# A change to a kernel

A Trainium2 kernel in raw Bass. Each change is traced through the code before it is run; then its result is given, and at the end why.

## The inputs

From the reference program:

~~~python
D_MODEL = 1024
BATCH = 1
SEQ = 256
DEPTH = 2
GRID_W = 64
CTX_LEN = 256
EPS = 1e-6
N_MOD = 6
HEAD_DIM = 64
N_Q_HEADS = 8
N_KV_HEADS = 2
Q_PER_KV = N_Q_HEADS // N_KV_HEADS
WINDOW = 128
ATTN_BLOCK = 128
BAND = 3 * ATTN_BLOCK
ROPE_BASE = 10000.0
FNET_GROUPS = 4
FNET_GROUP_DIM = 128
FNET_WIDTH = FNET_GROUPS * FNET_GROUP_DIM
HYENA_WIDTH = 512
HYENA_ORDER = 2
SHORT_CONV = 3
FILTER_EMB = 33
FILTER_BANDS = (FILTER_EMB - 1) // 2
FILTER_HIDDEN = 64
DECAY_TARGET = 1e-2
FAST_DECAY_PCT = 0.3
SLOW_DECAY_PCT = 1.5
ATTN_WIDTH = N_Q_HEADS * HEAD_DIM
KV_WIDTH = N_KV_HEADS * HEAD_DIM
N_BRANCHES = 3
Q_OFF = 0
K_OFF = Q_OFF + ATTN_WIDTH
V_OFF = K_OFF + KV_WIDTH
F_OFF = V_OFF + KV_WIDTH
H_OFF = F_OFF + FNET_WIDTH
G_OFF = H_OFF + (HYENA_ORDER + 1) * HYENA_WIDTH
IN_WIDTH = G_OFF + N_BRANCHES * D_MODEL
N_EXPERTS = 16
N_GROUPS = 4
EXPERTS_PER_GROUP = N_EXPERTS // N_GROUPS
TOP_K = 2
EXPERT_FF = 1024
EXPERT_BLOCK = 128
~~~

The reference program's inputs, by name, type and shape:

~~~text
x: float32 [1, 256, 1024]
c: float32 [1, 1024]
ctx: float32 [1, 256, 1024]
c_ctx: float32 [1024]
w_mod: float32 [2, 1024, 6144]
b_mod: float32 [2, 6144]
norm_mix: float32 [2, 1024]
norm_ffn: float32 [2, 1024]
w_in: float32 [2, 1024, 5888]
attn_sink: float32 [2, 8]
conv_w: float32 [2, 3, 1536]
conv_b: float32 [2, 1536]
filt_w1: float32 [2, 33, 64]
filt_b1: float32 [2, 64]
filt_freq: float32 [2, 64]
filt_w2: float32 [2, 64, 64]
filt_b2: float32 [2, 64]
filt_w3: float32 [2, 64, 2048]
hyena_bias: float32 [2, 2, 512]
w_branch_attn: float32 [2, 512, 1024]
w_branch_fnet: float32 [2, 512, 1024]
w_branch_hyena: float32 [2, 512, 1024]
w_out: float32 [2, 1024, 1024]
w_router: float32 [1024, 16]
b_router: float32 [16]
w_exp_gate: float32 [2, 16, 1024, 1024]
w_exp_up: float32 [2, 16, 1024, 1024]
w_exp_down: float32 [2, 16, 1024, 1024]
norm_final: float32 [1024]
~~~

## The kernel

This version passes the check below. Parts that the changes do not touch are left out, as marked.

~~~python
from contextlib import ExitStack
import concourse.bass as bass
from concourse import mybir
F32 = mybir.dt.float32
F32R = mybir.dt.float32r
I32 = mybir.dt.int32
ALU = mybir.AluOpType
ACT = mybir.ActivationFunctionType
AX = mybir.AxisListType
P = 128
D = 1024
KB = D // P
SEQ = 256
DEPTH = 2
HD = 64
# ... lines 16 to 19 left out
HY = 512
CH = 512
# ... lines 22 to 27 stand in the diff
ROWS_PER_PART = 64
OVER_BLOCKS = [3, 1]
# ... lines 30 to 38 left out
C_EXP = C_MASK + 2 * 512
C_END = C_EXP + 64
# ... lines 41 to 44 left out
    T = tokens_of(l)
    S = list(range(len(T) // 2))
# ... lines 47 to 91 left out
    for br in range(3):
# ... lines 93 to 110 left out
    return out
def filter_jobs(l, g):
# ... lines 113 to 129 stand in the diff
    taker = dict(jobs)
    DONE = {n: i + 1 for i, n in enumerate(order)}
    TAKEN, seen = {}, {"act": 0, "dve": 0}
    for n in order:
        seen[taker[n]] += 1
        TAKEN[n] = seen[taker[n]]
    def w_in(l, name, n, cols):
# ... lines 137 to 146 stand in the diff
        last = tokens_of(l)[-1]
        for c in ("v", "x1", "x2", "q", "kv", "f"):
            mix.append((("in", l, c), w_in(l, c, 0, 256 if c == "kv" else CH), ("in", l, c, 3 if c == "kv" else last)))
        for br, (g, wb) in enumerate((("ga", "w_branch_attn"), ("gf", "w_branch_fnet"), ("gh", "w_branch_hyena"))):
# ... lines 151 to 153 left out
        for n in range(2):
            mix.append((("o", l, n), A["w_out"][l, :, n * CH:(n + 1) * CH].rearrange("(k p) n -> p k n", p=P),
                        ("o", l, n, last)))
    slot_at, loads, base_loads, n_mix = {}, [0] * N_RAW, [], 0
# ... lines 158 to 171 stand in the diff
        def sb(name, shape, dt=F32):
            return ctx.enter_context(nc.sbuf_tensor(name, shape, dt))
        def sem(name):
            return ctx.enter_context(nc.semaphore(name))
        bank = [ctx.enter_context(nc.psum_tensor(f"bank{i}", [P, 512], F32)) for i in range(8)]
        ring_at = -(-nc.sbuf_base // 32) * 32
        ring = sb("ring", [P, 6 * SLOT])
# ... lines 179 to 181 left out
        hT = sb("hT", [P, KB, 512])
        work_at = -(-nc.sbuf_base // 32) * 32
        work = sb("work", [P, 8192])
        mixed_at = -(-nc.sbuf_base // 32) * 32
        mixed = sb("mixed", [P, 7168])
        const = sb("const", [P, C_END])
# ... lines 188 to 203 left out
        spectra = lent(6144, 5120).rearrange("p (o b n) -> p o b n", o=2, b=5)
# ... lines 205 to 207 left out
        out_tmp = lent(7680, 512)
# ... lines 209 to 224 stand in the diff
        hrow = work[:, 6144:8192].rearrange("p (i n) -> p i n", i=2)
        four = work[:, 0:1280]
        S_buf = work[:, 0:1024].rearrange("p (i n) -> p i n", i=2)
        P_buf = work[:, 1024:2048].rearrange("p (i n) -> p i n", i=2)
        PT = work[:, 2048:3072].rearrange("p (i k n) -> p i k n", i=2, k=4)
# ... lines 230 to 239 left out
        qT = mixed[:, 0:2048].rearrange("p (j n) -> p j n", j=4)
# ... lines 241 to 243 left out
        yaT = mixed[:, 3072:5120].rearrange("p (j n) -> p j n", j=4)
# ... lines 245 to 250 left out
        hT_flat = hT[:, :, :].rearrange("p k n -> p (k n)")
# ... lines 252 to 254 left out
        def parts(name, shape, at):
            return nc.alloc_sbuf_tensor_at(name, shape, F32R, offset=at)
        w_hi = parts("w_hi", [P, N_SPLIT, HALF], ring_at + 4 * M)
        w_lo = parts("w_lo", [P, N_SPLIT, HALF], ring_at + 4 * (M + N_SPLIT * HALF))
        hexpT_hi = parts("hexpT_hi", [P, 2, KB, P], hT_at)
# ... lines 260 to 265 stand in the diff
        m_lo = parts("m_lo", [P, 2 * SLOT], ring_at)
        hT_hi = parts("hT_hi", [P, KB, 512], hT_at)
        hT_lo = parts("hT_lo", [P, 4, KB, P], x_at)
        branch_hi = parts("branch_hi", [P, 4, 512], ring_at + 4 * (M + 4096))
        branch_lo = [parts(f"branch_lo{br}", [P, 4, 512], mixed_at + 4 * at) for br, at in enumerate((3072, 5120, 0))]
# ... lines 271 to 277 stand in the diff
        fcol = sb("fcol", [64, DEPTH, 3])
# ... lines 279 to 284 left out
        idx_tok = sb("idx_tok", [P, 2, 4], I32)
# ... lines 286 to 295 stand in the diff
        hp_dram = nc.dram_tensor("hp_dram", (DEPTH * 2, SEQ + 2, 3 * HY), F32, kind="Internal").ap()
        ys_dram = nc.dram_tensor("ys_dram", (P * NE, D), F32, kind="Internal").ap()
# ... lines 298 to 303 left out
        const_loaded = sem("const_loaded")
# ... lines 305 to 312 stand in the diff
        dve_step = sem("dve_step")
        act_step = sem("act_step")
        mod_stored = sem("mod_stored")
        zero_ready = sem("zero_ready")
        zero_stored = sem("zero_stored")
        ab_loaded = sem("ab_loaded")
        g_loaded = sem("g_loaded")
# ... lines 320 to 324 left out
        filt_loaded = sem("filt_loaded")
# ... lines 326 to 332 stand in the diff
        split_hi = sem("split_hi")
        split_lo = sem("split_lo")
        split_used = sem("split_used")
# ... lines 336 to 379 left out
        over = [{n: sem(f"over{l}_{n}") for n in ("w", "idx", "xs", "xt", "xe", "gu", "s", "h", "ht", "he", "d", "ys",
                                                  "st", "got", "pace")} for l in range(DEPTH)]
        ctx.enter_context(nc.allow_non_contiguous_dma(reason="small vectors laid along the partitions"))
# ... lines 383 to 389 stand in the diff
                return w[l, e, :, n * CH:(n + 1) * CH].rearrange("(k p) n -> p k n", p=P)
            return w[l, bass.ds(e, 1), :, n * CH:(n + 1) * CH].rearrange("o (k p) n -> p (o k) n", p=P)
# ... lines 392 to 398 left out
        def quarter(key, q):
            cols = 256 if key[0] == "in" and key[2] == "kv" else CH
            at = slot_at[key][0] * SLOT + q * 2 * cols
            return slice(at, at + 2 * cols), 2 * cols
# ... lines 403 to 419 left out
        def _(sp):
            owner = [None] * N_RAW
            def wait_place(i):
                if owner[i] is not None:
                    sp.wait_ge(owner[i][0], owner[i][1])
            def conv_loads(l, c):
                T = tokens_of(l)
                i = 3 * T_BEFORE[l] + c * len(T)
                for b in range(2):
                    sp.wait_ge(hp_stored[b], 16 * (i + len(T)) // 2)
# ... lines 430 to 436 stand in the diff
                    .then_inc(convw_loaded, 16)
                for tb in T:
                    if i >= 2:
                        sp.wait_ge(conv_done, i - 1)
                    for j in range(3):
                        r = (tb % 2) * P + j
# ... lines 443 to 448 stand in the diff
                while n < until:
                    key, src, last = mix[n]
# ... lines 451 to 456 left out
                    for half in range(2):
                        wait_place(2 * s + half)
                        part = slice(half * k2, (half + 1) * k2)
                        sp.dma_start(dst[:, part, :], src[:, part, :]).then_inc(slot_loaded[2 * s + half], 16)
# ... lines 461 to 468 stand in the diff
                def load(e, p):
# ... lines 470 to 509 left out
            sp.wait_ge(final_ready, 2)
            sp.dma_start(out[0, P:2 * P, :], final_rows[:, 1, :]).then_inc(out_stored, 16)
            sp.wait_ge(out_stored, 32)
        @block.gpsimd
        def _(pool):
# ... lines 515 to 534 stand in the diff
            for r in (0, SEQ + 1):
                pool.dma_start(hp_dram[:, r, :], zeros).then_inc(zero_stored, 16)
# ... lines 537 to 561 stand in the diff
                if l > 0:
                    pool.dma_start(B_bc, rows_of(l, 0)).then_inc(ab_loaded, 16)
                    pool.dma_start(A_bc, rows_of(l, 1)).then_inc(ab_loaded, 16)
# ... lines 565 to 582 stand in the diff
                    pool.wait_ge(rows_ready, ROWS_AT[l, 1] + k + 1)
# ... lines 584 to 655 left out
        def _(act):
            took = [0]
            def take(name):
# ... lines 659 to 672 stand in the diff
                    ready(k)
                    if k >= 2:
                        act.wait_ge(squared, SQUARES[ph] + k - 1)
                    nc.scalar.activation(hrow[:, k % 2, :], x[:, tb, :], ACT.Square,
                                         accum_out=stat[:, 0, k:k + 1]).then_inc(squared, 1)
            def root(ph, nt):
                act.wait_ge(var_ready, ph + 1)
                nc.scalar.activation(stat[:, 2, 0:nt], stat[:, 1, 0:nt], ACT.Sqrt).then_inc(root_ready, 1)
            def split_high(key):
                c = SPLIT_NO[key]
# ... lines 683 to 689 stand in the diff
                            act.wait_ge(mm_done, DONE[SPLIT[c - 1][1]])
                    cols, n = quarter(key, q)
                    nc.scalar.activation(m_hi[:, q, 0:n], ring[:, cols], ACT.Copy).then_inc(split_hi, 1)
# ... lines 693 to 699 stand in the diff
                for tb in tbs:
# ... lines 701 to 705 left out
            def filter_step(l, g):
                if g < 2:
                    act.wait_ge(sin_in, 2 * l + g + 1)
                    nc.scalar.activation(hid[0:64, 2 + g, :], hid[0:64, 0, :], ACT.Sin).then_inc(sin_out, 1)
                if g in (2, 4):
                    o = g // 4
                    if o:
                        act.wait_ge(mm_done, DONE[("fn", l, 0)])
                    for d in range(2):
# ... lines 715 to 734 stand in the diff
                if l:
                    squares(2 * l, range(4), lambda k: act.wait_ge(combined, T_BEFORE[l - 1] + k + 1))
                    root(2 * l, 4)
                for tb in range(4):
                    for half in range(2):
                        high_parts(l, tb, half, ("hT", l, 0, tb, half), hT_high)
                i = 3 * T_BEFORE[l]
                for c, name in enumerate(("v", "x1", "x2")):
                    ahead = split_high(("in", l, ("x1", "x2", "q")[c]))
                    for _ in range(3):
                        next(ahead)
# ... lines 746 to 945 left out
        def _(dve):
            steps = [0]
            took = [0]
            def link(ins):
                steps[0] += 1
                ins.then_inc(dve_step, 1)
                dve.wait_ge(dve_step, steps[0])
            def take(name):
# ... lines 954 to 980 stand in the diff
                link(nc.vector.tensor_scalar(h1, h0, INV_2PI, MAGIC, ALU.mult, ALU.add))
# ... lines 982 to 987 left out
            def taps(l, o):
# ... lines 989 to 997 left out
                for tt in range(2):
                    link(TT(filt_pm[:, 0, tt, :], filt[:, 0, tt, :], filt[:, 1, tt, :], ALU.add))
                    ins = TT(filt_pm[:, 1, tt, :], filt[:, 0, tt, :], filt[:, 1, tt, :], ALU.subtract)
                    link(ins) if tt == 0 else ins.then_inc(pm_ready, 1)
                dve.wait_ge(pm_ready, 2 * l + o + 1)
            def tap_norm(l, o):
                b = take(("fn", l, o))
                nc.vector.reciprocal(rnorm, b[:, :]).then_inc(dve_took, 1)
# ... lines 1006 to 1012 stand in the diff
                    dve.wait_ge(dve_took, took[0])
            def filter_step(l, g):
                if g < 2:
                    hidden_layer(l, g)
                elif g == 2:
                    taps(l, 0)
                elif g in (3, 5):
                    tap_norm(l, g // 4)
                elif g == 4:
                    tap_spectra(l, 0)
                    taps(l, 1)
                else:
                    tap_spectra(l, 1)
            def inverse_rms(ph, tbs):
                nt = len(tbs)
                dve.wait_ge(squared, [4, 8, 12, 14, 16][ph])
                nc.vector.tensor_scalar(stat[:, 1, 0:nt], stat[:, 0, 0:nt], 1.0 / D, EPS, ALU.mult, ALU.add)\
                    .then_inc(var_ready, 1)
                dve.wait_ge(root_ready, ph + 1)
                link(nc.vector.reciprocal(stat[:, 3, 0:nt], stat[:, 2, 0:nt]))
                link(TT(stat[:, 4, 0:nt], stat[:, 3, 0:nt], stat[:, 3, 0:nt], ALU.mult))
                link(TT(stat[:, 4, 0:nt], stat[:, 4, 0:nt], stat[:, 1, 0:nt], ALU.mult))
                link(nc.vector.tensor_scalar(stat[:, 4, 0:nt], stat[:, 4, 0:nt], -0.5, 1.5, ALU.mult, ALU.add))
                link(TT(stat[:, 3, 0:nt], stat[:, 3, 0:nt], stat[:, 4, 0:nt], ALU.mult))
            def split_low(key):
                for q in range(4):
                    dve.wait_ge(split_hi, 4 * SPLIT_NO[key] + q + 1)
# ... lines 1040 to 1058 stand in the diff
                TT(lo[:, tb, 4 * half:4 * half + 4, :], b[:, :].rearrange("p (k n) -> p k n", k=4),
                   hT_hi[:, 4 * half:4 * half + 4, tb * P:(tb + 1) * P].bitcast(F32), ALU.subtract).then_inc(dve_took, 1)
            def low_rows(l, tb):
                if l and tb < 2:
                    dve.wait_ge(x_stored, 16 * (tb + 1))
                for half in range(2):
# ... lines 1065 to 1072 stand in the diff
                        dve.wait_ge(mm_done, DONE[("hT", l, p, tbs[k - 2], 1)])
                        if p == 1:
# ... lines 1075 to 1105 left out
            for l in range(DEPTH):
# ... lines 1107 to 1199 left out
                for o in range(2):
# ... lines 1201 to 1218 left out
                    for s in range(nt // 2):
                        for tt in range(2):
# ... lines 1221 to 1224 left out
                            TT(hy_tmp[:, tt, :], b[:, :], hy_tmp[:, tt, :], ALU.add).then_inc(dve_took, 1)
                            dve.wait_ge(dve_took, took[0])
# ... lines 1227 to 1242 stand in the diff
                        for tb in T:
# ... lines 1244 to 1450 left out
        def _(pe):
            at = [0]
# ... lines 1453 to 1486 stand in the diff
                    for tt in range(2):
                        b = begin("f3", l, o, d, tt)
                        mm(b[:, :], hid[0:64, 3, tt * P:(tt + 1) * P],
                           w3[:, (2 * o + d) * HY:(2 * o + d + 1) * HY], True, True).then_inc(mm_done, 1)
# ... lines 1491 to 1496 left out
            def tap_spectra(l, o):
                pe.wait_ge(pm_ready, 2 * l + o + 1)
                for k, (blk, sign) in enumerate(((FR0, 0), (FR1, 0), (FIZ, 1), (FI1, 1), (FRN, 0))):
                    b = begin("fk", l, o, k)
                    for tt in range(2):
                        ins = mm(b[:, :], dft[:, tt, blk, :], filt_pm[:, sign, tt, :], tt == 0, tt == 1)
# ... lines 1503 to 1509 stand in the diff
                    pe.wait_ge(sin_out, 2 * l + 1)
                    b = begin("fl", l, 2)
                    mm(b[0:64, 0:SEQ], w2, hid[0:64, 2, :], True, True).then_inc(mm_done, 1)
                elif g == 2:
                    taps(l, 0)
                elif g in (3, 5):
                    if l == 0 and g == 3:
                        pe.wait_ge(const_loaded, 16)
                    tap_norm(l, g // 4)
                elif g == 4:
                    tap_spectra(l, 0)
# ... lines 1521 to 1528 stand in the diff
                nt = len(T)
# ... lines 1530 to 1551 left out
                def project(key, names, tbs, lo=hT_lo, ready=None):
                    n0 = 4 * SPLIT_NO[key]
                    if ready is None:
                        banks = [begin(*n) for n in names]
                        for q in range(4):
# ... lines 1557 to 1562 stand in the diff
                        b = begin(*name)
                        for q in range(4):
                            pe.wait_ge(split_lo, n0 + q + 1)
# ... lines 1566 to 1653 left out
                for br in range(3):
# ... lines 1655 to 1657 left out
                    for n in range(2):
                        banks = [begin("b", l, br, n, tb) for tb in T]
                        for q in range(4):
# ... lines 1661 to 1664 left out
                            for b, tb in zip(banks, T):
# ... lines 1666 to 1668 left out
                                ins = mm(b[:, :], tl, wh, False, q == 3)
                                if q == 3:
# ... lines 1671 to 1676 stand in the diff
                        b = begin("mT", l, tb, half)
# ... lines 1678 to 1694 left out
                for k in range(nt):
                    ins = mm(b[:, 64:64 + NE], ones, sel[:, k, :], k == 0, k == nt - 1)
# ... lines 1697 to 1702 stand in the diff
                        pe.wait_ge(xs_loaded[par], 8 * Lb + 16 * (e // 2 + 1))
# ... lines 1704 to 1799 left out
    const = np.zeros((128, C_END), f32)
# ... lines 1801 to 1837 left out
    scale = 1.0 / math.sqrt(256 * 128)
# ... lines 1839 to 1847 left out
    feats = np.concatenate([tt[:, None], np.cos(arg), -np.sin(arg)], -1).T
    deltas = np.abs(np.linspace(math.log(1e-2) / 1.5, math.log(1e-2) / 0.3, 512, dtype=f32))
    dec = np.exp(-tt[:, None] * deltas)
    decay = np.zeros((128, 3, 512), f32)
    decay[:, 0], decay[:, 1], decay[:, 2] = dec[:128], dec[128:], dec[:128]
    decay[0, 2] = 0.0
# ... lines 1854 to 1874 left out
~~~

## The check

Each version is built for the chip and then run in the instruction-level simulator with its race detector on. The run must end, and the outputs must be finite and agree with the reference within bounds. A version can fail by a data race, a semaphore race, a deadlock, NaN or inf, wrong values, a read of memory that it has not written, or a refusal by the build. The simulator fills memory that was never written with NaN and refuses most reads of bytes that still belong to an earlier tile. The race detector takes semaphore waits and drains, with what follows from them, as order. Queue order serves between TensorE's matmuls and transposes, except in the row-tile case below; on another engine it does not order a compute instruction's write after an earlier compute instruction's read, whatever the distance. It also counts as data races, when nothing orders them, two engines on one PSUM bank and 32-partition quadrant, reads included; two matmuls from different row tiles of one tiling mode into one bank and quadrant; and two Pool instructions in which different Q7 cores both read or both write the same 16 partitions, the cores being counted from each operand's start partition. A wait on an engine's compute instruction covers its earlier compute instructions. Most reads of SBUF or PSUM bytes last written under another tensor's name are refused, padding included.

## Change 1, to the kernel above

~~~diff
--- before.py
+++ after.py
@@ -22,6 +22,9 @@
 SLOT = KB * CH
 HALF = SLOT // 2
 N_RAW, N_SPLIT = 6, 3
+N_BANK = 7
+MOD_BANK = 7
+UNIT = 4 * CH
 PER_EXPERT = 12
 PER_LAYER = PER_EXPERT * NE
 W_OFF = {"q": 0, "kv": 512, "f": 768, "v": 1280, "x1": 1792, "x2": 2304, "ga": 2816, "gf": 3840, "gh": 4864}
@@ -113,17 +116,21 @@
     taps = [[("f3", l, o, d, tt) for d in range(2) for tt in range(2)] for o in range(2)]
     spec = [[("fk", l, o, b) for b in range(5)] for o in range(2)]
     return [[("fl", l, 1)], [("fl", l, 2)], taps[0], [("fn", l, 0)], spec[0] + taps[1], [("fn", l, 1)], spec[1]][g]
-FILTER_AFTER = [[1, 2, 3, 5, 6, 8, 9], [2, 3, 4, 5, 6, 7, 8]]
-OPENING = []
-for _l in range(DEPTH):
-    for _c in range(12):
-        OPENING.append(("mod", _l, _c))
-        if _c in FILTER_AFTER[_l]:
-            OPENING.append(("filter", _l, FILTER_AFTER[_l].index(_c)))
+GROUPS = [(l, part) for l in range(DEPTH) for part in range(3)]
+SCALE_ROWS = [(2, 3), (), (0, 1)]
+BIAS_LOADS = [4 + len(SCALE_ROWS[part]) for _, part in GROUPS]
+UNITS_BEFORE = [0, KB, 5 * KB, 6 * KB]
+RIDES = [{(br, "g", k): 1 for br in range(3) for k in range(8)}
+         | {(br, "b", k): 1 for br in range(3) for k in (1, 3, 5)[:3 if br < 2 else 2]},
+         {(k // 8, "g", k % 8): 1 for k in range(2, 24, 3)}]
+OPENING = [("filter", 0, 0), ("unit", 0), ("unit", 1), ("filter", 0, 1), ("unit", 2), ("unit", 3), ("filter", 0, 2),
+           ("filter", 0, 3), ("unit", 4), ("unit", 5), ("filter", 0, 4), ("unit", 6), ("unit", 7), ("group", 0),
+           ("filter", 0, 5), ("filter", 0, 6)] + [("filter", 1, g) for g in range(7)]
 def hybrid_kernel(nc, A, out):
     jobs = []
-    for kind, l, i in OPENING:
-        jobs += [(n, "dve") for n in ([(kind, l, i)] if kind == "mod" else filter_jobs(l, i))]
+    for kind, *what in OPENING:
+        if kind == "filter":
+            jobs += [(n, "dve") for n in filter_jobs(*what)]
     for l in range(DEPTH):
         jobs += plan_jobs(l)
     order = [n for n, _ in jobs]
@@ -137,10 +144,6 @@
         o = W_OFF[name] + n * CH
         return A["w_in"][l, :, o:o + cols].rearrange("(k p) n -> p k n", p=P)
     mix = []
-    for l in range(DEPTH):
-        for c in range(12):
-            mix.append((("mod", l, c), A["w_mod"][l, :, c * CH:(c + 1) * CH].rearrange("(p k) n -> p k n", p=P),
-                        ("mod", l, c)))
     layer_start = []
     for l in range(DEPTH):
         layer_start.append(len(mix))
@@ -158,14 +161,14 @@
     for l in range(DEPTH):
         until = layer_start[l + 1] if l + 1 < DEPTH else len(mix)
         for key, _, _ in mix[n_mix:until]:
-            s = n_mix % 2 if key[0] == "mod" else (n_mix - layer_start[l]) % 2
+            s = (n_mix - layer_start[l]) % 2
             loads[2 * s] += 1
             loads[2 * s + 1] += 1
             slot_at[key] = (s, 16 * loads[2 * s])
             n_mix += 1
         base_loads.append(list(loads))
         loads = [x + PER_LAYER // N_RAW for x in loads]
-    SPLIT = [(key, last) for key, _, last in mix if key[0] in ("mod", "in", "g", "b", "o")]
+    SPLIT = [(key, last) for key, _, last in mix if key[0] in ("in", "g", "b", "o")]
     SPLIT_NO = {key: i for i, (key, _) in enumerate(SPLIT)}
     ctx = ExitStack()
     with ctx:
@@ -209,16 +212,14 @@
         hid = lent(11264, 1024).rearrange("p (i n) -> p i n", i=4)
         pq = lent(11264, 1024).rearrange("p (i n) -> p i n", i=2)
         hy_bias = lent(11264, 1024).rearrange("p (o n) -> p o n", o=2)
-        x_flat = x[:, :, :].rearrange("p t n -> p (t n)")
-        w3 = x_flat[0:64, 0:2048]
-        w1 = x_flat[0:33, 2048:2112]
-        w2 = x_flat[0:64, 2112:2176]
-        feats = x_flat[0:33, 2304:2560]
-        decay = x_flat[:, 2560:4096].rearrange("p (i n) -> p i n", i=3)
-        mod_rows = [work[0:2, 0:6 * D], mixed[0:2, 0:6 * D]]
-        zeros = work[0:4, 6144:6144 + 3 * HY]
-        rnorm = mixed[:, 6144:6656]
-        norm_rows = hT[0:2, :, :].rearrange("p k n -> p (k n)").rearrange("p (l i n) -> p l i n", l=2, i=2)
+        w3 = mixed[0:64, 0:2048]
+        w1 = mixed[0:33, 2048:2112]
+        w2 = mixed[0:64, 2112:2176]
+        zero_i = mixed[:, 2176:2176 + ROWS_PER_PART].bitcast(I32)
+        feats = mixed[0:33, 2304:2560]
+        decay = mixed[:, 2560:4096].rearrange("p (i n) -> p i n", i=3)
+        rnorm = mixed[:, 4096:4608]
+        zeros = mixed[0:4, 5632:5632 + 3 * HY]
         A_bc = work[:, 0:2048].rearrange("p (s n) -> p s n", s=2)
         B_bc = work[:, 2048:4096].rearrange("p (s n) -> p s n", s=2)
         G_bc = work[:, 4096:6144].rearrange("p (s n) -> p s n", s=2)
@@ -260,6 +261,10 @@
         hexpT_lo = parts("hexpT_lo", [P, 2, KB, P], hT_at + 4 * 2048)
         xsT_hi = parts("xsT_hi", [P, 2, KB, P], mixed_at + 4 * 2048)
         xsT_lo = parts("xsT_lo", [P, 2, KB, P], work_at)
+        unit_first = [ring[:, 3 * HALF:4 * HALF], work[:, 0:UNIT], work[:, UNIT:2 * UNIT], work[:, 2 * UNIT:3 * UNIT],
+                      hT_flat[:, 0:UNIT], hT_flat[:, UNIT:2 * UNIT], ring[:, 4 * HALF:5 * HALF],
+                      ring[:, 5 * HALF:6 * HALF]]
+        unit_ride = [work[:, 6144:6144 + UNIT], work[:, 0:UNIT], work[:, UNIT:2 * UNIT]]
         final_w = mixed[:, 2048:3072]
         final_rows = mixed[:, 0:2048].rearrange("p (i n) -> p i n", i=2)
         m_hi = parts("m_hi", [P, 4, 2 * CH], ring_at + 4 * 2 * SLOT)
@@ -271,7 +276,6 @@
         mT_lo = parts("mT_lo", [P, 4, KB, P], ring_at + 4 * M)
         c_raw = sb("c_raw", [P, 2, KB])
         c_act = sb("c_act", [P, KB, 2])
-        c_both = parts("c_both", [P, KB, 64], mixed_at + 4 * 6656)
         wr = sb("wr", [P, KB, NE])
         br_bc = sb("br_bc", [P, NE])
         sink = sb("sink", [P, DEPTH, NH])
@@ -286,10 +290,9 @@
         tok_id = sb("tok_id", [P, 4], I32)
         idx_exp = sb("idx_exp", [P, NE], I32)
         idx_over = sb("idx_over", [P, 1], I32)
-        zero_i = work[:, 7680:7680 + ROWS_PER_PART].bitcast(I32)
         most = sb("most", [P, 1], I32)
         pace = fcol[:, 0, 0:2]
-        idx_beyond = c_act[:, 0:4, :].rearrange("p k s -> p (k s)").rearrange("p (i t) -> p i t", i=2).bitcast(I32)
+        idx_beyond = c_raw[:, 0, :].rearrange("p (i t) -> p i t", i=2).bitcast(I32)
         spec_dram = nc.dram_tensor("spec_dram", (DEPTH, P, 2 * 5 * HY), F32, kind="Internal").ap()
         x_dram = nc.dram_tensor("x_dram", (P * 2, D), F32, kind="Internal").ap()
         mod_dram = nc.dram_tensor("mod_dram", (DEPTH, 2, 6, D), F32, kind="Internal").ap()
@@ -305,8 +308,10 @@
         small_loaded = sem("small_loaded")
         c_loaded = sem("c_loaded")
         c_ready = sem("c_ready")
-        c_low = sem("c_low")
-        c_cleared = sem("c_cleared")
+        unit_loaded = [sem(f"unit_loaded{i}") for i in range(KB)]
+        unit_used = sem("unit_used")
+        mod_bias_loaded = sem("mod_bias_loaded")
+        mod_made = sem("mod_made")
         mm_done = sem("mm_done")
         act_took = sem("act_took")
         dve_took = sem("dve_took")
@@ -326,7 +331,7 @@
         four_loaded = sem("four_loaded")
         bias_loaded = sem("bias_loaded")
         sin_in = sem("sin_in")
-        spec_stored = sem("spec_stored")
+        spec_stored = [sem(f"spec_stored{i}") for i in range(2)]
         spec_loaded = sem("spec_loaded")
         x_loaded = sem("x_loaded")
         x_stored = sem("x_stored")
@@ -383,7 +388,18 @@
         block = ctx.enter_context(nc.Block())
         T_BEFORE = [0, 4]
         ROWS_AT = {(0, 0): 0, (0, 1): 4, (1, 0): 8, (1, 1): 12}
-        N_SMALL = 16 * 9
+        N_SMALL = 16 * 4
+        def group_stage(g):
+            at = 2048 if g else 4608
+            return mixed[:, at:at + CH], mixed[:, at + CH:at + 2 * CH]
+        def unit_at(u):
+            if u < KB:
+                return unit_first[u], unit_loaded[u], 16
+            b = (u - KB) % 3
+            return unit_ride[b], unit_loaded[b], 16 * ((u - KB) // 3 + 2)
+        def unit_src(u):
+            l, part = GROUPS[u // KB]
+            return A["w_mod"][l, :, part * UNIT:(part + 1) * UNIT].rearrange("(p k) n -> p k n", p=P)[:, u % KB, :]
         def expert_w(l, name, e, n):
             w = A[name]
             if isinstance(e, int):
@@ -430,7 +446,8 @@
                 if c > 0:
                     sp.wait_ge(conv_done, i)
                 elif l == 0:
-                    sp.wait_ge(mod_stored, 16 * DEPTH)
+                    sp.wait_ge(mod_stored, 64)
+                    sp.wait_ge(zero_stored, 64)
                 sp.dma_start(conv_w[:, 0:3, :], A["conv_w"][l, :, c * HY:(c + 1) * HY].partition_broadcast(P))\
                     .then_inc(convw_loaded, 16)
                 sp.dma_start(conv_w[:, 3, :], A["conv_b"][l, c * HY:(c + 1) * HY].partition_broadcast(P))\
@@ -443,6 +460,12 @@
                         sp.dma_start(stage[:, i % 2, j, :], hp_dram[2 * l + tb // 2, r:r + P, c * HY:(c + 1) * HY])\
                             .then_inc(stage_loaded[i % 2], 16)
                     i += 1
+            for u in range(KB):
+                dst, loaded, _ = unit_at(u)
+                sp.dma_start(dst, unit_src(u)).then_inc(loaded, 16)
+                if u == 3:
+                    sp.dma_start(const[:, :], A["k_const"]).then_inc(const_loaded, 16)
+            owner[3] = (unit_used, 1)
             n = 0
             for l in range(DEPTH):
                 until = layer_start[l + 1] if l + 1 < DEPTH else len(mix)
@@ -461,8 +484,6 @@
                         owner[2 * s + half] = (mm_done, DONE[last])
                     if key in SPLIT_NO and src.shape[-1] >= CH:
                         owner[2 * s] = (split_used, 3 * SPLIT_NO[key] + 2)
-                    if n == 1:
-                        sp.dma_start(const[:, :], A["k_const"]).then_inc(const_loaded, 16)
                     n += 1
                     if key[0] == "in" and key[2] in ("x2", "q", "kv"):
                         conv_loads(key[1], ("x2", "q", "kv").index(key[2]))
@@ -515,20 +536,47 @@
             def rows_of(l, j):
                 return mod_dram[l, :, j, :].partition_broadcast(P)
             small = [
-                (mod_rows[0], A["b_mod"][0].partition_broadcast(2)),
-                (mod_rows[1], A["b_mod"][1].partition_broadcast(2)),
-                (norm_rows[:, :, 0, :], A["norm_mix"].partition_broadcast(2)),
-                (norm_rows[:, :, 1, :], A["norm_ffn"].partition_broadcast(2)),
                 (wr[:, :, :], A["w_router"].rearrange("(k p) e -> p k e", p=P)),
                 (br_bc[:, :], A["b_router"].partition_broadcast(P)),
                 (sink[:, :, :], A["attn_sink"].partition_broadcast(P)),
                 (tok_id[:, :], A["k_tok"]),
-                (fcol[:, :, 0], A["filt_b1"].rearrange("l h -> h l")),
             ]
+            def filter_weights(l):
+                for dst, src in ((w1, A["filt_w1"][l]), (w2, A["filt_w2"][l]), (feats, A["k_feats"]), (w3, A["filt_w3"][l]),
+                                 (decay, A["k_decay"].rearrange("p (i n) -> p i n", i=3))):
+                    pool.dma_start(dst, src).then_inc(filt_loaded, 16)
+            def bias_rows(g):
+                l, part = GROUPS[g]
+                bias, scale = group_stage(g)
+                for j in range(4):
+                    c = 4 * part + j
+                    pool.dma_start(bias[32 * j:32 * j + 2, :], A["b_mod"][l, c * CH:(c + 1) * CH].partition_broadcast(2))\
+                        .then_inc(mod_bias_loaded, 16)
+                    if j in SCALE_ROWS[part]:
+                        norm_g = A["norm_ffn" if part else "norm_mix"][l, (c % 2) * CH:(c % 2 + 1) * CH]
+                        pool.dma_start(scale[32 * j:32 * j + 2, :], norm_g.partition_broadcast(2))\
+                            .then_inc(mod_bias_loaded, 16)
+            def store_group(g):
+                l, part = GROUPS[g]
+                pool.wait_ge(mod_made, 4 * (g + 1))
+                for j in range(4):
+                    c = 4 * part + j
+                    pool.dma_start(mod_dram[l, :, c // 2, (c % 2) * CH:(c % 2 + 1) * CH],
+                                   group_stage(g)[0][32 * j:32 * j + 2, :]).then_inc(mod_stored, 16)
+            def load_unit(u):
+                dst, loaded, _ = unit_at(u)
+                if u - KB >= 3:
+                    pool.wait_ge(unit_used, u - 2)
+                pool.dma_start(dst, unit_src(u)).then_inc(loaded, 16)
+            pool.dma_start(fcol[:, :, 0], A["filt_b1"].rearrange("l h -> h l")).then_inc(filt_loaded, 16)
+            pool.dma_start(fcol[:, :, 1], A["filt_freq"].rearrange("l h -> h l")).then_inc(filt_loaded, 16)
+            pool.dma_start(fcol[:, :, 2], A["filt_b2"].rearrange("l h -> h l")).then_inc(filt_loaded, 16)
+            filter_weights(0)
+            pool.dma_start(x[:, 0:2, :], A["x"][0].rearrange("(t p) n -> p t n", p=P)).then_inc(x_loaded, 16)
+            pool.dma_start(x[:, 2:4, :], A["ctx"][0].rearrange("(t p) n -> p t n", p=P)).then_inc(x_loaded, 16)
+            bias_rows(0)
             for dst, src in small:
                 pool.dma_start(dst, src).then_inc(small_loaded, 16)
-            pool.dma_start(fcol[:, :, 1], A["filt_freq"].rearrange("l h -> h l")).then_inc(filt_loaded, 16)
-            pool.dma_start(fcol[:, :, 2], A["filt_b2"].rearrange("l h -> h l")).then_inc(filt_loaded, 16)
             pool.memset(zeros, 0.0).then_inc(zero_ready, 1)
             pool.memset(zero_i, 0).then_inc(zero_ready, 1)
             pool.wait_ge(zero_ready, 2)
@@ -537,25 +585,17 @@
             for l in range(DEPTH):
                 pool.dma_start(row_tok_of[l].rearrange("(p m) o -> p (m o)", p=P), zero_i).then_inc(zero_stored, 16)
             pool.wait_ge(zero_stored, 16 * 4)
+            store_group(0)
+            pool.wait_ge(dve_took, TAKEN[("f3", 0, 1, 1, 1)])
+            filter_weights(1)
+            pool.wait_ge(mod_stored, 64)
+            pool.dma_start(B_bc, rows_of(0, 0)).then_inc(ab_loaded, 16)
+            pool.dma_start(A_bc, rows_of(0, 1)).then_inc(ab_loaded, 16)
             for l in range(DEPTH):
-                if l > 0:
-                    pool.wait_ge(dve_took, TAKEN[("f3", l - 1, 1, 1, 1)])
-                for dst, src in ((w1, A["filt_w1"][l]), (w2, A["filt_w2"][l]), (w3, A["filt_w3"][l]),
-                                 (feats, A["k_feats"]), (decay, A["k_decay"].rearrange("p (i n) -> p i n", i=3))):
-                    pool.dma_start(dst, src).then_inc(filt_loaded, 16)
-                if l == 1:
-                    pool.dma_start(B_bc, rows_of(0, 0)).then_inc(ab_loaded, 16)
-                    pool.dma_start(A_bc, rows_of(0, 1)).then_inc(ab_loaded, 16)
                 for o in range(2):
                     pool.wait_ge(dve_took, TAKEN[("fk", l, o, 4)])
                     pool.dma_start(spec_dram[l, :, o * 5 * HY:(o + 1) * 5 * HY],
-                                   spectra[:, o, :, :].rearrange("p b n -> p (b n)")).then_inc(spec_stored, 16)
-                if l == DEPTH - 1:
-                    pool.dma_start(x[:, 0:2, :], A["x"][0].rearrange("(t p) n -> p t n", p=P)).then_inc(x_loaded, 16)
-                    pool.dma_start(x[:, 2:4, :], A["ctx"][0].rearrange("(t p) n -> p t n", p=P)).then_inc(x_loaded, 16)
-                pool.wait_ge(dve_took, TAKEN[("mod", l, 11)])
-                pool.dma_start(mod_dram[l].rearrange("s j n -> s (j n)"), mod_rows[l]).then_inc(mod_stored, 16)
-                pool.wait_ge(mod_stored, 16 * (l + 1))
+                                   spectra[:, o, :, :].rearrange("p b n -> p (b n)")).then_inc(spec_stored[o], 16)
             for l in range(DEPTH):
                 T = tokens_of(l)
                 Lb = NE * l
@@ -565,18 +605,36 @@
                 pool.wait_ge(conv_done, 3 * (T_BEFORE[l] + len(T)))
                 pool.dma_start(four, A["k_four"]).then_inc(four_loaded, 16)
                 pool.dma_start(spectra.rearrange("p o b n -> p (o b n)"), spec_dram[l]).then_inc(spec_loaded, 16)
+                u0, u1 = UNITS_BEFORE[l + 1], UNITS_BEFORE[l + 2]
+                pool.wait_ge(mm_done, DONE[("qT", l, T[-1])])
+                load_unit(u0)
                 pool.wait_ge(mm_done, DONE[("fy", l, len(T) // 2 - 1, 3)])
                 pool.dma_start(hy_bias, A["hyena_bias"][l].partition_broadcast(P)).then_inc(bias_loaded, 16)
+                pool.wait_ge(mm_done, DONE[("yaT", l, T[-1])])
+                bias_rows(u0 // KB)
                 pool.wait_ge(y_ready, 2 * (T_BEFORE[l] + len(T)))
-                pool.dma_start(G_bc, rows_of(l, 2)).then_inc(g_loaded, 16)
                 pool.wait_ge(mm_done, DONE[("c", l, 1, len(T) // 2 - 1, 1)])
-                pool.dma_start(B_bc, rows_of(l, 3)).then_inc(ab_loaded, 16)
-                pool.dma_start(A_bc, rows_of(l, 4)).then_inc(ab_loaded, 16)
+                if l:
+                    pool.dma_start(G_bc, rows_of(l, 2)).then_inc(g_loaded, 16)
+                for u in range(u0 + 1, u1):
+                    load_unit(u)
+                    if u > u0 + KB and u % KB == 2:
+                        store_group(u // KB - 1)
+                    if u > u0 + KB and u % KB == 3:
+                        pool.wait_ge(mod_stored, 64 * (u // KB))
+                        bias_rows(u // KB)
+                        if l == 0 and u // KB == 2:
+                            pool.dma_start(G_bc, rows_of(l, 2)).then_inc(g_loaded, 16)
                 pool.wait_ge(mm_done, DONE[("g", l, 2, 1, T[-1])])
                 x_src = A["x"][0] if l == 0 else x_dram
                 pool.dma_start(x[:, 0:2, :], x_src.rearrange("(t p) n -> p t n", p=P)).then_inc(x_loaded, 16)
                 if len(T) > 2:
                     pool.dma_start(x[:, 2:4, :], A["ctx"][0].rearrange("(t p) n -> p t n", p=P)).then_inc(x_loaded, 16)
+                pool.wait_ge(unit_used, u1)
+                store_group(u1 // KB - 1)
+                pool.wait_ge(mod_stored, 64 * (u1 // KB))
+                pool.dma_start(B_bc, rows_of(l, 3)).then_inc(ab_loaded, 16)
+                pool.dma_start(A_bc, rows_of(l, 4)).then_inc(ab_loaded, 16)
                 pool.wait_ge(dve_took, TAKEN[("o", l, 1, T[-1])])
                 pool.dma_start(G_bc, rows_of(l, 5)).then_inc(g_loaded, 16)
                 for k, tb in enumerate(T):
@@ -659,14 +717,11 @@
                 assert taker[name] == "act" and TAKEN[name] == took[0] + 1, name
                 took[0] += 1
                 act.wait_ge(mm_done, DONE[name])
-                return bank[(DONE[name] - 1) % 8]
+                return bank[(DONE[name] - 1) % N_BANK]
             act.dma_start(c_raw[:, 0, :], A["c"].rearrange("o (p k) -> p (o k)", p=P)).then_inc(c_loaded, 16)
             act.dma_start(c_raw[:, 1, :], A["c_ctx"].rearrange("(p k) -> p k", p=P)).then_inc(c_loaded, 16)
             act.wait_ge(c_loaded, 32)
             nc.scalar.activation(c_act[:, :, :], c_raw[:, :, :].rearrange("p s k -> p k s"), ACT.Silu).then_inc(c_ready, 1)
-            act.wait_ge(c_ready, 1)
-            act.wait_ge(c_cleared, 1)
-            nc.scalar.activation(c_both[:, :, 0:2], c_act[:, :, :], ACT.Copy).then_inc(c_ready, 1)
             SQUARES = [0, 4, 8, 12, 14]
             def squares(ph, tbs, ready):
                 for k, tb in enumerate(tbs):
@@ -683,7 +738,9 @@
                 s, v = slot_at[key]
                 for q in range(4):
                     act.wait_ge(slot_loaded[2 * s + q // 2], v)
-                    if c:
+                    if c == 0:
+                        act.wait_ge(unit_used, KB)
+                    else:
                         if q < 3:
                             act.wait_ge(split_used, 3 * (c - 1) + q + 1)
                         else:
@@ -693,7 +750,7 @@
                     yield
             def high_parts(l, tb, half, name, out_sem):
                 act.wait_ge(mm_done, DONE[name])
-                b = bank[(DONE[name] - 1) % 8]
+                b = bank[(DONE[name] - 1) % N_BANK]
                 nc.scalar.activation(hT_hi[:, 4 * half:4 * half + 4, tb * P:(tb + 1) * P],
                                      b[:, :].rearrange("p (k n) -> p k n", k=4), ACT.Copy).then_inc(out_sem, 1)
             def transposed(l, ph, tbs):
@@ -715,20 +772,15 @@
                         for tt in range(2):
                             act.wait_ge(dve_took, TAKEN[("f3", l, o, d, tt)])
                             nc.scalar.activation(filt_abs[:, d, tt, :], filt[:, d, tt, :], ACT.Abs).then_inc(abs_ready, 1)
-            for _ in split_high(("mod", 0, 0)):
-                pass
-            for kind, l, i in OPENING:
+            for kind, *what in OPENING:
                 if kind == "filter":
-                    filter_step(l, i)
-                elif (l, i) == (DEPTH - 1, 11):
-                    root(0, 4)
-                    for _ in split_high(("in", 0, "v")):
-                        pass
-                else:
-                    if (l, i) == (DEPTH - 1, 10):
+                    filter_step(*what)
+                    if what == [0, 4]:
                         squares(0, range(4), lambda k: act.wait_ge(x_loaded, 32))
-                    for _ in split_high(("mod", l, i + 1) if i < 11 else ("mod", l + 1, 0)):
-                        pass
+                    if what == [0, 6]:
+                        for _ in split_high(("in", 0, "v")):
+                            pass
+            root(0, 4)
             for l in range(DEPTH):
                 T = tokens_of(l)
                 Lb = NE * l
@@ -954,27 +1006,27 @@
                 assert taker[name] == "dve" and TAKEN[name] == took[0] + 1, name
                 took[0] += 1
                 dve.wait_ge(mm_done, DONE[name])
-                return bank[(DONE[name] - 1) % 8]
+                return bank[(DONE[name] - 1) % N_BANK]
             def TT(o, a, b, op):
                 return nc.vector.tensor_tensor(o, a, b, op)
-            nc.vector.memset(c_both[:, :, :].bitcast(F32), 0.0).then_inc(c_cleared, 1)
-            dve.wait_ge(c_ready, 2)
-            TT(c_both[:, :, 32:34], c_act[:, :, :], c_both[:, :, 0:2].bitcast(F32), ALU.subtract).then_inc(c_low, 1)
-            def modulation(l, c):
-                take_row = take(("mod", l, c))
-                row = mod_rows[l][:, c * CH:(c + 1) * CH]
-                link(TT(row, take_row[0:2, :], row, ALU.add))
-                TT(row, take_row[32:34, :], row, ALU.add).then_inc(dve_took, 1)
-                dve.wait_ge(dve_took, took[0])
-                if c in (2, 3, 8, 9):
-                    link(nc.vector.scalar_tensor_tensor(out=row, in0=row, scalar=1.0,
-                                                        in1=norm_rows[:, l, c // 6, (c % 2) * CH:(c % 2 + 1) * CH],
-                                                        op0=ALU.add, op1=ALU.mult))
+            def modulation(g):
+                part = GROUPS[g][1]
+                rows, scale = group_stage(g)
+                dve.wait_ge(unit_used, KB * (g + 1))
+                dve.wait_ge(mod_bias_loaded, 16 * sum(BIAS_LOADS[:g + 1]))
+                for j in range(4):
+                    at = slice(32 * j, 32 * j + 2)
+                    ins = TT(rows[at, :], bank[MOD_BANK][at, :], rows[at, :], ALU.add)
+                    if j in SCALE_ROWS[part]:
+                        link(ins)
+                        ins = nc.vector.scalar_tensor_tensor(out=rows[at, :], in0=rows[at, :], scalar=1.0,
+                                                             in1=scale[at, :], op0=ALU.add, op1=ALU.mult)
+                    ins.then_inc(mod_made, 1)
             def hidden_layer(l, n):
                 b = take(("fl", l, n + 1))
                 h0, h1 = hid[0:64, 0, :], hid[0:64, 1, :]
                 if n == 0:
-                    dve.wait_ge(filt_loaded, 16 * (7 + 5 * l))
+                    dve.wait_ge(filt_loaded, 16 * (8 + 5 * l))
                 nc.vector.tensor_scalar(h0, b[0:64, 0:SEQ], fcol[:, l, 2 * n:2 * n + 1], fcol[:, l, 1:2],
                                         ALU.add, ALU.mult).then_inc(dve_took, 1)
                 dve.wait_ge(dve_took, took[0])
@@ -1006,7 +1058,7 @@
                 dve.wait_ge(dve_took, took[0])
             def tap_spectra(l, o):
                 if l:
-                    dve.wait_ge(spec_stored, 16 * (o + 1))
+                    dve.wait_ge(spec_stored[o], 16)
                 for k in range(5):
                     b = take(("fk", l, o, k))
                     TT(spectra[:, o, k, :], b[:, :], rnorm, ALU.mult).then_inc(dve_took, 1)
@@ -1040,19 +1092,12 @@
                     cols, n = quarter(key, q)
                     TT(m_lo[:, cols], ring[:, cols], m_hi[:, q, 0:n].bitcast(F32), ALU.subtract).then_inc(split_lo, 1)
                     yield
-            for _ in split_low(("mod", 0, 0)):
-                pass
+            for kind, *what in OPENING:
+                if kind == "filter":
+                    filter_step(*what)
+                elif kind == "group":
+                    modulation(*what)
             dve.wait_ge(small_loaded, N_SMALL)
-            for kind, l, i in OPENING:
-                if kind == "filter":
-                    filter_step(l, i)
-                    continue
-                if (l, i) != (DEPTH - 1, 11):
-                    for _ in split_low(("mod", l, i + 1) if i < 11 else ("mod", l + 1, 0)):
-                        pass
-                else:
-                    inverse_rms(0, range(4))
-                modulation(l, i)
             def low_parts(l, tb, half, name, lo, in_sem, v):
                 b = take(name)
                 dve.wait_ge(in_sem, v)
@@ -1065,8 +1110,7 @@
                     low_parts(l, tb, half, ("hT", l, 0, tb, half), hT_lo, hT_high, 8 * l + 2 * tb + half + 1)
             def norm(l, p, tbs):
                 ph = 2 * l + p
-                if ph:
-                    inverse_rms(ph, tbs)
+                inverse_rms(ph, tbs)
                 dve.wait_ge(ab_loaded, 32 * (ph + 1))
                 for k, tb in enumerate(tbs):
                     if k >= 2:
@@ -1227,16 +1271,24 @@
                             TT(y, hy_tmp[:, tt, :], z[:, tb, 1 + o, :], ALU.mult).then_inc(y_ready, 1)
                         dve.wait_ge(y_ready, 2 * T_BEFORE[l] + o * nt + 2 * (s + 1))
                 for br in range(3):
-                    for _ in split_low(("g", l, br, 1)):
-                        pass
+                    for q, _ in enumerate(split_low(("g", l, br, 1))):
+                        if (l, br, q) == (0, 2, 1):
+                            modulation(3)
                     w = nt * P
                     dve.wait_ge(branch_high, 3 * l + br + 1)
                     TT(branch_lo[br][:, :, 0:w], branch_T[br][:, :, 0:w], branch_hi[:, :, 0:w].bitcast(F32),
                        ALU.subtract).then_inc(branch_low, 1)
-                    for _ in split_low(("b", l, br)):
-                        pass
+                    for q, _ in enumerate(split_low(("b", l, br))):
+                        if (l, br, q) == (0, 1, 0):
+                            modulation(2)
+                    if (l, br) == (0, 0):
+                        modulation(1)
+                    if (l, br) == (1, 2):
+                        modulation(5)
                     low = split_low(("g", l, br + 1, 0) if br < 2 else ("o", l, 0))
                     for n in range(2):
+                        if n and (l, br) == (0, 2):
+                            modulation(4)
                         if n:
                             for _ in range(3):
                                 next(low)
@@ -1453,34 +1505,36 @@
             def begin(*name):
                 i = at[0]
                 assert order[i] == name, (order[i], name)
-                if i >= 8:
-                    old = order[i - 8]
+                if i >= N_BANK:
+                    old = order[i - N_BANK]
                     pe.wait_ge(act_took if taker[old] == "act" else dve_took, TAKEN[old])
                 at[0] += 1
-                return bank[i % 8]
+                return bank[i % N_BANK]
             def mm(o, a, b, first, last):
                 return nc.tensor.matmul(o, a, b, start=first, stop=last)
             def turn(dst, src, n):
                 for j in range(n):
                     ins = nc.tensor.transpose(dst[:, j * P:(j + 1) * P], src[:, j * P:(j + 1) * P], ident)
                 return ins
-            pe.wait_ge(c_low, 1)
-            def modulation(l, c):
-                key = ("mod", l, c)
-                b = begin(*key)
-                for q in range(4):
-                    pe.wait_ge(split_lo, 4 * SPLIT_NO[key] + q + 1)
-                    at, _ = quarter(key, q)
-                    for k in range(2):
-                        kk = 2 * q + k
-                        wh = m_hi[:, q, k * CH:(k + 1) * CH]
-                        wl = m_lo[:, at.start + k * CH:at.start + (k + 1) * CH]
-                        mm(b[0:64, :], c_both[:, kk, :], wh, kk == 0, False)
-                        ins = mm(b[0:64, :], c_both[:, kk, :], wl, False, kk == KB - 1)
-                    if q < 3:
-                        ins.then_inc(split_used, 1)
-                    else:
-                        ins.then_inc(mm_done, 1)
+            unit = [0]
+            def modulation():
+                u = unit[0]
+                unit[0] += 1
+                g, k = u // KB, u % KB
+                src, loaded, v = unit_at(u)
+                if u == 0:
+                    pe.wait_ge(c_ready, 1)
+                if k == 0 and g:
+                    pe.wait_ge(mod_made, 4 * g)
+                pe.wait_ge(loaded, v)
+                for j in range(4):
+                    ins = nc.tensor.matmul(bank[MOD_BANK][32 * j:32 * j + 2, :], c_act[:, k, :],
+                                           src[:, j * CH:(j + 1) * CH], start=k == 0, stop=k == KB - 1,
+                                           tile_position=(0, 32 * j))
+                ins.then_inc(unit_used, 1)
+            def ride(l, br, kind, at):
+                if (br, kind, at) in RIDES[l]:
+                    modulation()
             def taps(l, o):
                 pe.wait_ge(sin_out, 2 * l + 2)
                 for d in range(2):
@@ -1503,7 +1557,7 @@
                     ins.then_inc(mm_done, 1)
             def filter_step(l, g):
                 if g == 0:
-                    pe.wait_ge(filt_loaded, 16 * (7 + 5 * l))
+                    pe.wait_ge(filt_loaded, 16 * (8 + 5 * l))
                     b = begin("fl", l, 1)
                     mm(b[0:64, 0:SEQ], w1, feats, True, True).then_inc(mm_done, 1)
                 elif g == 1:
@@ -1521,8 +1575,11 @@
                     taps(l, 1)
                 else:
                     tap_spectra(l, 1)
-            for kind, l, i in OPENING:
-                modulation(l, i) if kind == "mod" else filter_step(l, i)
+            for kind, *what in OPENING:
+                if kind == "unit":
+                    modulation()
+                elif kind == "filter":
+                    filter_step(*what)
             pe.wait_ge(small_loaded, N_SMALL)
             for l in range(DEPTH):
                 T = tokens_of(l)
@@ -1557,6 +1614,8 @@
                             pe.wait_ge(split_lo, n0 + q + 1)
                             for b, tb in zip(banks, tbs):
                                 part_products(b, lo, tb, key, q, tb == tbs[-1])
+                            if key[0] == "g":
+                                ride(l, key[2], "g", 4 * key[3] + q)
                         return
                     for name, tb in zip(names, tbs):
                         pe.wait_ge(dve_took, TAKEN[ready(tb)])
@@ -1671,6 +1730,7 @@
                                     ins.then_inc(mm_done, 1)
                             if q < 3 and n == 1:
                                 ins.then_inc(split_used, 1)
+                            ride(l, br, "b", 4 * n + q)
                 for k, tb in enumerate(T):
                     pe.wait_ge(merged_ready, 2 * T_BEFORE[l] + nt + k + 1)
                     for half in range(2):
@@ -1697,6 +1757,7 @@
                 ins.then_inc(mm_done, 1)
                 pe.wait_ge(act_took, TAKEN[("r", l, T[-1])])
                 pe.wait_ge(dve_took, TAKEN[("cnt", l)])
+                pe.wait_ge(mod_made, 4 * UNITS_BEFORE[l + 2] // KB)
                 Wb = l * PER_LAYER
                 def turn_xs(e, par):
                     if isinstance(e, int):
~~~

### Trace

1. The diff in order.
 - Constants: N_BANK=7, MOD_BANK=7, UNIT=2048; GROUPS, RIDES, OPENING replaced.
 - Jobs, mix, slot_at and SPLIT lose "mod".
 - Filter operands, zeros and zero_i move to `mixed`, and rnorm moves within it; unit_first and unit_ride views are added; c_both goes; idx_beyond moves to c_raw.
 - Semaphores unit_loaded, unit_used, mod_bias_loaded, mod_made are added; spec_stored becomes a list of two.
 - SP: conv wait changed, unit loads added, owner[3] set.
 - Pool: loads reordered, group stores and unit loads added, and the old per-layer mod store with its wait removed.
 - ACT: c_both copy gone, split_high waits unit_used at c==0.
 - DVE: modulation(g) at set places. PE: modulation() in column tiles, rides, a wait on mod_made before experts.

2. Unit counts. RIDES[0] has 3·8 "g" plus 3+3+2 "b" = 32 units, and UNITS_BEFORE goes 8 to 40. RIDES[1] takes k=2,5,…,23, which is 8, giving 48. The final waits 4·40//8=20 and 4·48//8=24 equal 4 per group for 5 and 6 groups. Counts agree.

3. The PE write: `bank[MOD_BANK][32 * j:32 * j + 2, :]` with `tile_position=(0, 32 * j)`. These are four column tiles of one row tile, in four quadrants of bank 7. Does the start of one clear another's bits? The Trainium skill's PSUM page clears per bank and written quadrant, so each chain keeps its own. DVE reads after unit_used 8(g+1), and the next group starts after mod_made 4g. Other jobs use i % 7, so bank 7 is private in the printed lines.

4. Can rides deadlock? In layer 0, br 0 "g" runs units 8–15 and "b" 16–18; br 1 "g" runs 19–26 and "b" 27–29; br 2 "g" runs 30–37 and "b" 38, 39.
 - Unit 16 needs mod_made 8. DVE does modulation(1) after split_low of b(0), which depends only on finished g products.
 - Unit 24 sits at g(1,1) q=1 and needs mod_made 12. DVE does modulation(2) after q=0 of b(1), whose m_hi quarter frees at split_used of g(1,1) q=0, earlier on PE.
 - Unit 32 sits at g(2,0) q=2; modulation(3) follows q=1 of g(2,1), which needs g(2,0) q=1.
 - Unit 39 is in b(2) n=0; modulation(4) comes at n=1.
 ACT's own order there is left out; the printed dependencies contain no cycle.

5. Unit buffers. u=8 uses unit_loaded[0] at 32; u=11 waits unit_used 9, so unit 8 is consumed. The last, u=39, waits 37 and loads work[0:2048], and A_bc overwrites it after `pool.wait_ge(unit_used, u1)` = 40. In the opening, units 1–3 in work precede A_bc/B_bc through mod_stored 64, which needs unit_used 8. Ring half 3 is guarded by owner[3]. m_hi over halves 4 and 5 is guarded by `act.wait_ge(unit_used, KB)`. These close.

6. Stage rows. Group 0 uses mixed 4608:5632, between rnorm (ends 4608) and zeros (start 5632). Later groups use 2048:3072, outside yaT and the branch_lo ranges. bias_rows(2) is issued after mod_stored 128, so group 1's stores are out. BIAS_LOADS 6,4,6 matches the DMAs in bias_rows. No overlap.

7. c_act now lives to the last unit, and idx_beyond moves to c_raw[:, 0, :], 8 words read only by the early Silu. filt_loaded is 3 fcol + 5 = 8 for layer 0 and 13 for layer 1, matching 16·(8+5l).

8. The removed block in Pool: after each layer's two spec stores it issued the mod_dram store and executed `pool.wait_ge(mod_stored, 16 * (l + 1))`. SP too waited `mod_stored, 16 * DEPTH` before the first conv_w load. Those waits met an increment of a Pool DMA issued after the spec stores. What now waits for layer 1's spec stores?

9. New Pool order: store_group(0), filter_weights(1), wait mod_stored 64, B_bc, A_bc, then four spec stores into `spec_stored[o]`, then the layer loop. The waits on spec_stored: `if l: dve.wait_ge(spec_stored[o], 16)`. That covers only layer 0's stores, value 16 on each. Layer 1's raise each to 32, and no printed line waits for 32. Unchanged left-out lines were written for one semaphore, so they cannot wait usefully on what is now a list.

10. Could another wait cover them? mod_stored 64 comes from group 0's stores, earlier than the spec stores; so do ab_loaded 32, x_loaded 32 and zero_stored 64. The next Pool DMAs after the layer 1 spec stores are four and `pool.dma_start(spectra..., spec_dram[l])`, after conv_done 12. conv_done comes from DVE work fed by SP loads, and neither waits for the spec stores. DVE leaves tap_spectra(1, 1) after dve_took and goes to norm, waiting ab_loaded 32.

11. The collision: layer 1's `spec_dram` store reads `spectra[:, o, :, :]`, and layer 0's spectra load writes the same lent 6144:11264. In addition the conv buffers, stage (2·3·512 = 3072 words) and conv_w (4·512 = 2048), total 5120; their placement is left out, so whether they share bytes with spectra is open. SP's loads into them have only mod_stored 64 and zero_stored 64 ahead.

12. Does one Pool queue order the store's reads before the load's write? The Trainium skill's DMA page says nothing orders DMAs across the 16 engines and gives only the completion semaphore as order. Between compute instructions the check accepts queue order only on TensorE. So the read of spectra and the later write stand unordered.

13. Weighing: unit rides, bank 7 and the mixed layout hold on the printed lines. The lost completion wait on layer 1's spec stores is there on every schedule, so the forecast is a data race on the lent spectra bytes, met in layer 0 at the conv loads or at the spectra reload. The remaining doubt is whether the detector grants order to DMAs of one queue.

Verdict before the run: it fails with a data race (chance of passing: 20 in 100).

### Result

The version failed with a data race.

~~~text
RaceCondition: Single-core race (core 0)
WRITE(ring) without proper synchronization with prior op READ(ring) that updates spec_stored0 to 32, but this WRITE only waited on spec_stored0 >= 16. The prior op is SDMA packets on SWDGE queue 0 (qPoolDynamic) engines 0,1,2,3,4,5,6,7,8,9,10,11,12,13,14,15 (#37 on engine 0).
Prior Instruction I-768 :  PL DMACopy wait:S[dve_took]>=34 out=[dt.float32@spec_dram_set+655360:[[5120, 128], [1, 2560]]] in=[dt.float32@ring_set+18432:[[24576, 128], [1, 2560]]] queue=qPoolDynamic mode=Copy oob_is_err=True cce_op=AluOpType.bypass single_packet=False ant_dge_precooked=False  update:S[spec_stored0]+=16
Current Instruction I-1516 : ACT Activation wait:S[mm_done]>=53 out=[dt.float32@ring_set+18432:[[24576, 128], [1, 512]]] in=[dt.float32@bank3_set:[[512, 128], [1, 512]], 0, 1, 0] func=ActivationFunctionType.Copy  update:S[act_took]++1
~~~

## Trying a fix

Step 9 found it: nothing waits for layer 1's stores, which bring each `spec_stored[o]` to 32. I-768 is the `o=0` store, reading 2560 words from ring word 18432; `dve_took>=34` is its wait. I-1516 is ACT's 512-word write there, job 53, holding only `spec_stored0 >= 16`. The repair gives both 32s to DVE before `norm`.

~~~diff
--- before.py
+++ after.py
@@ -1098,4 +1098,6 @@
                 elif kind == "group":
                     modulation(*what)
+            for o in range(2):
+                dve.wait_ge(spec_stored[o], 16 * DEPTH)
             dve.wait_ge(small_loaded, N_SMALL)
             def low_parts(l, tb, half, name, lo, in_sem, v):
~~~

Job 53 is a projection that needs DVE's normalized rows and low parts, so ACT's write inherits both waits; the conv loads and Pool's reload of `spec_dram` should follow from it too. Each semaphore gets two increments of 16, and the layer 1 stores need only DVE work already issued, so no cycle arises. The risk is a second fault among the moved buffers or in left-out lines that the first race hid. Chance of passing: 77 in 100.

The patched version stopped with an error in the simulator.

~~~text
RuntimeError: Attempt to update semaphore #110 unit_loaded0 in software dma but it must start at 0 and instead its value is 16
~~~

### A second try, on top of the first

The first fault no longer shows; the simulator now stops at one it hid. Pool's load of unit 8, a software DMA, increments `unit_loaded[0]`, which SP's load of unit 0 had left at 16, and a software DMA's semaphore must start at 0. `unit_loaded[1]` and `[2]` repeat this, so Pool needs semaphores SP never touches. Giving Pool 0 to 2 and SP 3 to 7, units 4 to 7 sharing the last at 64, adds none. The same function hides another slip: layer 1's first ride is unit 40, and (40 - 8) % 3 = 2 picks work 2048:4096. Pool loads it after `qT`, likely before attention has finished with `PT` at work 2048:3072. Layer 0's unit 8 takes buffer 0, clear of it; unit 40 must as well.

~~~diff
--- before.py
+++ after.py
@@ -395,7 +395,9 @@
         def unit_at(u):
             if u < KB:
-                return unit_first[u], unit_loaded[u], 16
-            b = (u - KB) % 3
-            return unit_ride[b], unit_loaded[b], 16 * ((u - KB) // 3 + 2)
+                return unit_first[u], unit_loaded[3 + min(u, 4)], 16 if u < 4 else 64
+            late = 1 if u >= 5 * KB else 0
+            r = u - KB + late
+            b = r % 3
+            return unit_ride[b], unit_loaded[b], 16 * (r // 3 + 1 - (late if b == 2 else 0))
         def unit_src(u):
             l, part = GROUPS[u // KB]
~~~

Layer 0 loads the buffers 11, 11 and 10 times, so units 40, 41 and 42 reach 12, 12 and 11 times 16, as the formula gives. Unit 43 reuses unit 40's buffer and waits `unit_used` 41; the first three find 40 from layer 0's end. SP's shared wait of 64 counts all four loads, none of which waits on PE. What remains is a race in left-out lines around the ride buffers or stage rows. Chance of passing: 73 in 100.

The patched version passed the check.

The run bears out both semaphore repairs: the store waits cure the race, and the split clears the refusal. The patched version was not run on a chip. Moving unit 40 rests on left-out attention lines and was not tested alone. The claim that job 53 inherits DVE's waits through a projection rests on left-out lines too. Given up are overlap of layer 1's spec stores with `norm`, and unit 4's start before units 5 to 7 land.

## Why change 1 failed

Two rules decide it. A DMA's source may be overwritten by a compute instruction only once something ordered after its reads has been waited for; the completion semaphore gives that. Before the change, `x_loaded` 32 likely gave it to ACT: the x loads were issued after the spec stores on Pool's queue, and within one ring a later packet's write follows an earlier packet's read. The change issued them first, and the first `mod_dram` store too.

The second fault is of another kind. The Trainium skill's DMA page asks for a dedicated semaphore that is 0 at its first DMA use. SP's opening loads raised `unit_loaded[0]`, `[1]` and `[2]`, and Pool's rides then reused them. The old program had no unit loads, so the question did not arise.

On a chip the store could read overwritten spectra; whether its timing does so is not run.

The trace in hindsight. Steps 8 to 10 decided the first fault. Step 13, "met in layer 0 at the conv loads or at the spectra reload", is false: an ACT copy met it. Step 11's "only mod_stored 64 and zero_stored 64 ahead" is false too: `conv_loads` first waits on `hp_stored[b]`; the placement of stage and conv_w stays open.

Step 12's "stand unordered" is too strong: within one ring the reload's write follows the store's earlier read. Across engines nothing is ordered, and no run reached that pair without a wait that covers it, so step 13's doubt is not settled.

Step 5 wrote down "u=8 uses unit_loaded[0] at 32" and missed that SP had made the first 16 of it, which the first try's run refused. Step 13's claim that the unit rides hold on the printed lines is false for the same reason. Step 5's "These close" is doubtful for layer 1 as well: unit 40 took `work[2048:4096]`, over `PT`, right after `qT`. That is a likely race, which the patched version avoids but no run showed.

To carry over. When DMAs are moved earlier in a queue, list the waits on their semaphores that also covered transfers issued before them, and check every later writer of those transfers' source bytes, compute engines included. When a second queue takes over a buffer, give its software DMAs a semaphore that is still at 0.
